# Two-layer hybrid network: FFN, SSD, LRU, gated mixing, latent attention, retention

A Trainium2 kernel in raw Bass, and a series of changes to it. Each change is traced through the code, then its result is given.

The kernel keeps the activations `x` in SBUF and runs loops of `LAYERS` trips over feed-forward blocks and two mixers, while weights arrive as a stream of units. Each unit is loaded by DMA into one of six raw slots and split by ScalarE and VectorE into a high and a low part, `w_h` and `w_l`, which TensorE combines in three matmuls per product. `run_steps` walks a mixer's products step by step and advances side generators twice per step, once for TensorE work and once for the other engines. TensorE, VectorE, ScalarE and Pool each have a lane with a completion semaphore, and marks taken with `sofar()` or returned by an instruction are what another lane waits on. `settled()` hands out the VectorE, ScalarE and Pool marks from the end of an earlier step, `lag` steps back.

## The inputs

The reference program's inputs, by name, type and shape:

~~~text
x: float32 [1, 256, 1024]
ffn1_pre_g: float32 [2, 1024]
ffn1_post_g: float32 [2, 1024]
ffn1_w_gu: float32 [2, 1024, 5632]
ffn1_w_down: float32 [2, 2816, 1024]
mix_pre_g: float32 [2, 1024]
mix_post_g: float32 [2, 1024]
mix_w_in: float32 [2, 1024, 2566]
mix_w_out: float32 [2, 1024, 1024]
lru_conv_w: float32 [2, 4, 384]
lru_conv_b: float32 [2, 384]
lru_w_r: float32 [2, 6, 64, 64]
lru_b_r: float32 [2, 384]
lru_w_i: float32 [2, 6, 64, 64]
lru_b_i: float32 [2, 384]
lru_lambda: float32 [2, 384]
ssd_conv_w: float32 [2, 4, 896]
ssd_conv_b: float32 [2, 896]
ssd_dt_bias: float32 [2, 6]
ssd_a_log: float32 [2, 6]
ssd_d: float32 [2, 6]
ssd_norm_g: float32 [2, 384]
sgu_ln_g: float32 [2, 256]
sgu_ln_b: float32 [2, 256]
sgu_w_s: float32 [2, 4, 128, 128]
sgu_b_s: float32 [2, 4, 128]
ffn2_pre_g: float32 [2, 1024]
ffn2_post_g: float32 [2, 1024]
ffn2_w_gu: float32 [2, 1024, 5632]
ffn2_w_down: float32 [2, 2816, 1024]
positions_2: int32 [1, 256]
ffn1_norm_2: float32 [2, 1024]
ffn1_w_gate_2: float32 [2, 1024, 2816]
ffn1_w_up_2: float32 [2, 1024, 2816]
ffn1_w_down_2: float32 [2, 2816, 1024]
mix_norm_2: float32 [2, 1024]
w_in_2: float32 [2, 1024, 2464]
ret_head_norm_2: float32 [2, 4, 128]
q_lat_norm_2: float32 [2, 256]
w_uq_2: float32 [2, 256, 768]
kv_lat_norm_2: float32 [2, 128]
w_ukv_2: float32 [2, 128, 1024]
qn_nope_2: float32 [2, 64]
qn_rope_2: float32 [2, 32]
kn_nope_2: float32 [2, 64]
kn_rope_2: float32 [2, 32]
w_o_2: float32 [2, 1024, 1024]
ffn2_norm_2: float32 [2, 1024]
ffn2_w_gate_2: float32 [2, 1024, 2816]
ffn2_w_up_2: float32 [2, 1024, 2816]
ffn2_w_down_2: float32 [2, 2816, 1024]
~~~

## The kernel

This version passes the check below. Parts that the changes do not touch are left out, as marked.

~~~python
from contextlib import contextmanager
import numpy as np
import concourse.bass as bass
import concourse.mybir as mybir
from concourse.alu_op_type import AluOpType as ALU
F32 = mybir.dt.float32
F32R = mybir.dt.float32r
I32 = mybir.dt.int32
ACT = mybir.ActivationFunctionType
AX = mybir.AxisListType
ET = mybir.EngineType
P = 128
T = 256
CH = 128
D = 1024
KD = D // P
FF = 2816
KF = FF // P
LAYERS = 2
EPS = 1e-6
RAW_SLOTS = 6
SPLIT_SLOTS = 6
SPLIT_AHEAD = 4
UNITS = 162
JOINT_AHEAD = 2
STREAM = 2 * LAYERS * UNITS + JOINT_AHEAD
LN_HALF = float(np.log(0.5))
LN_MIN = 2.0 ** -60
# ... lines 29 to 38 left out
GAIN_NAMES = ("ffn1_pre", "ffn1_post", "mix_pre", "mix_post", "ffn2_pre", "ffn2_post")
GAIN, GAIN_COLS = columns([(name, KD) for name in GAIN_NAMES])
# ... lines 41 to 49 left out
CONST, CONST_COLS = columns([
# ... lines 51 to 53 left out
def constants():
    c = np.zeros((P, CONST_COLS), np.float32)
    def put(name, a):
        at, n = CONST[name]
        c[:, at:at + n] = np.asarray(a, np.float32).reshape(P, n)
# ... lines 59 to 83 left out
    for name, w in (("inv128", 128), ("inv32", 32)):
        inv = (1.0 / theta ** (np.arange(0, w, 2, dtype=np.float32) / np.float32(w)))
        put(name, np.tile(inv.astype(np.float32), P // (w // 2))[:, None])
# ... lines 87 to 92 left out
    def now(self, ahead=0):
        return (self.n + ahead, tuple(self.turns))
class Turn:
    def __init__(self, register, adds):
        self.register, self.adds = register, adds
class Book:
    def __init__(self, per_turn):
        self.per_turn, self.counts, self.loops = per_turn, [], 0
    @contextmanager
    def loop(self, nc, trips, engines):
        key, self.loops = self.loops, self.loops + 1
        with nc.Fori(0, trips, engines=engines) as i:
            starts = [c.n for c in self.counts]
            for c in self.counts:
                c.turns.append(Turn(i, self.per_turn.get((key, c.name), 1)))
            yield i
            for c, start in zip(self.counts, starts):
                added = c.n - start
                self.per_turn[(key, c.name)] = added
                c.turns.pop()
                c.n = start + trips * added
# ... lines 114 to 120 left out
class Lane:
    def __init__(self, nc, book, engine, name):
        self.engine, self.name = engine, name
        self.sem = nc.alloc_semaphore(f"{name}_done")
# ... lines 125 to 131 left out
    def wait(self, *marks):
        latest = {}
        for sem, (n, turns) in marks:
            known = [m for m in (self.seen.get(sem), latest.get(sem)) if m and m[1] == turns]
            if all(n > m[0] for m in known):
                latest[sem] = (n, turns)
        for sem, mark in latest.items():
            self.engine.wait_ge(sem, value(mark))
        self.seen.update(latest)
    def sofar(self):
        return (self.sem, self.count.now())
def build(nc, aps, per_turn):
    book = Book(per_turn)
    PE = Lane(nc, book, nc.tensor, "pe")
    V = Lane(nc, book, nc.vector, "dve")
    A = Lane(nc, book, nc.scalar, "act")
    G = Lane(nc, book, nc.gpsimd, "pool")
# ... lines 149 to 152 left out
    COMPUTE = (ET.Pool, ET.Activation, ET.PE, ET.DVE)
    def sb(name, shape, dt=F32):
        return nc.alloc_sbuf_tensor(f"sb_{name}", shape, dt)
# ... lines 156 to 177 left out
    acc = nc.alloc_psum_tensor("acc", [P, KD, T], F32)
    ps = [nc.alloc_psum_tensor(f"ps{i}", [P, 512], F32) for i in range(4)]
    ps_gate, ps_up, ps_s, ps_m = ps
    bank = [acc[:, 2 * i:2 * i + 2, :].rearrange("p a t -> p (a t)") for i in range(4)]
    def C(name):
        at, n = CONST[name]
        return const[:, at:at + n]
    ident = C("ident")
    def gain(name):
        at, n = GAIN[name]
        return gain_now[:, at:at + n]
    def table(name):
        nc.scalar.preload_act_table_set(name)
    EXP_LN, SILU, GELU, SIGMOID = ("natural_log_exp_and_others", "silu_and_others",
                                   "gelu_apprx_tanh_and_others", "sigmoid_and_others")
    landed = [nc.alloc_semaphore(f"unit_landed_{s}") for s in range(RAW_SLOTS)]
    high_done, low_done = nc.alloc_semaphore("high_done"), nc.alloc_semaphore("low_done")
    split_of_slot = [Count(f"split_of_slot_{s}", book) for s in range(RAW_SLOTS)]
    splits, used = Count("splits", book), Count("used", book)
    def load(slot, unit):
        nc.sync.dma_start(raw[:, slot, :], aps["stream"][unit]).then_inc(landed[slot], 16)
    x_loaded, table_sem = nc.alloc_semaphore("x_loaded"), nc.alloc_semaphore("tables_loaded")
# ... lines 200 to 208 left out
    for s in range(JOINT_AHEAD):
        nc.sync.wait_ge(low_done, (rounds - 1) * RAW_SLOTS + s + 1)
        load(s, rounds * RAW_SLOTS + s)
    def split_unit(freed=None):
        slot, ring = splits.n % RAW_SLOTS, splits.n % SPLIT_SLOTS
        count = split_of_slot[slot]
        loaded = (landed[slot], count.now(16))
        A.wait(loaded, freed or PE.sofar())
        act(w_h[:, ring, :], raw[:, slot, :], ACT.Copy).then_inc(high_done, 1)
        V.wait((high_done, splits.now(1)))
        tt(w_l[:, ring, :], raw[:, slot, :], w_h[:, ring, :].bitcast(F32),
           ALU.subtract).then_inc(low_done, 1)
        count.n += 16
        splits.n += 1
# ... lines 223 to 230 left out
    def product(out, wh, wl, xh, xl, start, stop):
        mm(out, wh, xh, start=start, stop=False, skip_group_check=True)
        mm(out, wh, xl, start=False, stop=False, skip_group_check=True)
        return lambda: mm(out, wl, xh, start=False, stop=stop, skip_group_check=True)
    def project(out, tiles, ready=(), x_h=xg_h, x_l=xg_l, k_tiles=range(KD)):
        wh, wl = tiles
        last = len(k_tiles) - 1
        for n, k in enumerate(k_tiles):
            if n < len(ready):
                PE.wait(ready[n])
            final = product(out, wh[:, k, :], wl[:, k, :], x_h[:, n, :], x_l[:, n, :],
                            n == 0, n == last)
            if n < last:
                final()
        return PE(final)
    def inverse_rms(out, scratch, sums, n, w, bias=None):
        a = A(act, scratch, sums, ACT.Ln, bias=eps[:, 0:1], scale=1.0 / n, w=w)
        extra = {} if bias is None else {"bias": bias[:, 0:1]}
        return A(act, out, scratch, ACT.Exp, scale=-0.5, w=[a], **extra)
    def sum_squares(out, sq, tiles, w, sums=ones):
        PE.wait(*w)
        for k in range(tiles):
            m = (lambda k=k: mm(out, sums, sq[:, k, :], start=k == 0, stop=k == tiles - 1))
            if k < tiles - 1:
                m()
        return PE(m)
    def pre_norm(g, update):
# ... lines 258 to 270 left out
        return ready, sq
    def statistics(sq):
        v = V(tt, squares[:, 0:4, :], squares[:, 0:4, :], squares[:, 4:8, :], ALU.add, w=[sq])
        return V(tt, squares[:, 0:2, :], squares[:, 0:2, :], squares[:, 2:4, :], ALU.add, w=[v])
    def x_rms(v):
        s = sum_squares(ps_s[:, 0:T], squares, 2, [v])
        return inverse_rms(rms[:, :], rms[:, :], ps_s[:, 0:T], D, [s, V.sofar()])
    def split_two(freed=None):
        for _ in range(2):
            split_unit(freed)
    gate_free, hid_ready = nc.alloc_semaphore("gate_free"), nc.alloc_semaphore("hid_ready")
    gates, downs, hids = Count("gates", book), Count("downs", book), Count("hids", book)
    def scaled_gate(g):
        V.wait(g)
        tt(gate_s[:, :], ps_gate[:, 0:T], rms[:, :], ALU.mult).then_inc(gate_free, 1)
        gates.n += 1
        A.wait((gate_free, gates.now()))
        return A(act, gate_s[:, :], gate_s[:, :], ACT.Silu)
# ... lines 289 to 315 left out
    def ffn(g, update):
        ready, sq = pre_norm(g, update)
        def first_gate_up():
# ... lines 319 to 323 left out
            clear_acc([ready[-1]])
            V.wait(x_rms(v))
            table(SILU)
            silu = scaled_gate(g)
# ... lines 328 to 342 left out
        hh = gate_up(1)
        table(EXP_LN)
        hidden_low(hh, 1)
        down(0, split=False)
        return down(1, split=False)
    def post_norm(ends, g, half):
        v, before = None, V.sofar()
        for i, b in enumerate(bank):
            sq = squares[:, 2 * i:2 * i + 2, :]
            a = A(act, sq, acc[:, 2 * i:2 * i + 2, :], ACT.Square, w=[ends[i], before])
            if i in (1, 2):
                v = V(tt, squares[:, 0:2, :], squares[:, 0:2, :], sq, ALU.add,
                      w=[a] + ([v] if v else []))
        for k, w in ((0, v), (1, v), (6, a), (7, a)):
            s = PE(mm, ps_s[:, 0:T], ones, squares[:, k, :], start=k == 0, stop=k == 7, w=[w])
        def scaled(k):
            A(act, post[:, k, :], acc[:, k, :], ACT.Copy, scale=g[:, k:k + 1], w=[before])
        for k in range(4):
            scaled(k)
        r = inverse_rms(rms[:, :], rms[:, :], ps_s[:, 0:T], D, [s, V.sofar()],
                        ln_half if half else None)
        for k in range(4, KD):
            scaled(k)
        after_scaled = A.sofar()
        def update(i):
            t = slice(2 * i, 2 * i + 2)
            v = V(tt, post[:, t, :], post[:, t, :],
                  rms[:, :].unsqueeze(1).broadcast_to([P, 2, T]), ALU.mult,
                  w=[r if i < 2 else after_scaled])
            return G(gtt, x[:, t, :], x[:, t, :], post[:, t, :], ALU.add, w=[v, a])
        return update
    def add_scaled(ends, scale):
        def update(i):
            t = slice(2 * i, 2 * i + 2)
            return V(stt, x[:, t, :], acc[:, t, :], scale, x[:, t, :], ALU.mult, ALU.add,
                     w=[ends[i]])
        return update
    def as_loaded(i):
        return V.sofar()
    history = []
    def settled():
        return history[0]
    def run_steps(steps, starts, lag):
        running = []
        history[:] = lag * [[V.sofar(), A.sofar(), G.sofar()]]
        after_product = PE.sofar()
        for n, step in enumerate(steps):
            before, leave = after_product, step()
            after_product = PE.sofar()
            running += starts.get(n, ())
            for part in ("TensorE", "others"):
                if part == "others":
                    leave()
                    if n < 2:
                        split_two(before)
                    elif n < len(steps) - 2:
                        split_unit(before)
                running = [w for w in running if next(w, "done") != "done"]
            history[:] = history[1:] + [[V.sofar(), A.sofar(), G.sofar()]]
        assert not running
    def chain(*works):
        for w in works:
            yield from w
    def pause():
        yield
        yield
    def beside(*functions):
        yield
        for f in functions:
            f()
        yield
    late = []
    in_bank = [ps_gate, ps_up, bank[2]]
    free = {}
    def in_tile(b, out, ready=(), stat=None):
        def step():
            tiles = unit(False)
            if b in free:
                PE.wait(free[b])
            m = project(in_bank[b][:, 0:T], tiles, ready)
            def leave(r=()):
                free[b] = V(tt, out, in_bank[b][:, 0:T], rms[:, :], ALU.mult,
                            w=[m, V.sofar(), *r])
            if stat:
                def defer():
                    v = statistics(stat)
                    late.append(lambda: leave([x_rms(v)]))
                return defer
            def leave_with_first():
                if late:
                    late.pop()()
                leave()
            return leave_with_first
        return step
    def out_steps(order):
        ends, split, acc_free = [], {}, []
        def split_tile(n):
            slot, k = n % 2, order[n]
            h = A(act, hid_h[:, slot, :], mix[:, k, :], ACT.Copy,
                  w=[V.sofar(), G.sofar(), split.get(("used", n - 2), PE.sofar())])
            split[n] = V(tt, hid_l[:, slot, :], mix[:, k, :], hid_h[:, slot, :].bitcast(F32),
                         ALU.subtract, w=[h])
        def first():
            yield
            split_tile(0)
        def make(n):
            def step():
                slot = n % 2
                wh, wl = unit(False)
                if n == 0:
                    clear_acc(acc_free + ([free[2]] if 2 in free else []))
                PE.wait(split[n])
                for d in range(KD):
                    final = product(acc[:, d, :], wh[:, d, :], wl[:, d, :], hid_h[:, slot, :],
                                    hid_l[:, slot, :], False, d == KD - 1)
                    if d % 2 and n == KD - 1:
                        ends.append(PE(final))
                    elif d == KD - 1:
                        split["used", n] = PE(final)
                    else:
                        final()
                return (lambda: split_tile(n + 1)) if n < KD - 1 else (lambda: None)
            return step
        def acc_read():
            acc_free.extend([V.sofar(), A.sofar()])
        return [make(n) for n in range(KD)], first, acc_read, ends
# ... lines 469 to 492 left out
    PAD = 3
# ... lines 494 to 517 left out
    norm_r = ret_v
    mla_s, mla_p, mla_pt = carve(2, 384), carve(2, 384), carve(2, 384)
    small = carve(2, 8)
    vz_t = carve(4, 128)
# ... lines 522 to 527 left out
    gains_sem = nc.alloc_semaphore("gains_loaded")
    positions_sem = nc.alloc_semaphore("positions_loaded")
    param_sem = nc.alloc_semaphore("param_loads")
    param_loads = Count("param_loads", book)
    pos_f, turn, part_t = (start_t[:, i, :] for i in range(3))
    pos_i = cos_m[:, :].bitcast(I32)
    nc.scalar.dma_start(all_gain[:, :, :, :], aps["gains"]).then_inc(gains_sem, 16)
    nc.gpsimd.dma_start(pos_i, aps["positions"].to_broadcast([P, T])).then_inc(positions_sem, 16)
    G(nc.gpsimd.memset, zero[:, :].bitcast(F32), 0.0)
    G(nc.gpsimd.memset, ones, 1.0)
    G(nc.gpsimd.memset, eps[:, :], EPS)
    G(nc.gpsimd.memset, ln_half[:, :], LN_HALF)
    G(nc.gpsimd.memset, conv_in[:, :, 0:PAD], 0.0)
    G(nc.gpsimd.tensor_copy, pos_f, pos_i, w=[(positions_sem, (16, ()))])
    tables = (table_sem, (16, ()))
    for lane in (PE, V, A):
        lane.wait((gains_sem, (16, ())), (x_loaded, (16, ())), G.sofar())
    def rotary_angles():
        gts, gtt = nc.gpsimd.tensor_scalar, nc.gpsimd.tensor_tensor
        two_pi = 2.0 * np.pi
        part1 = 6.28125
        part2 = float(np.round((two_pi - part1) * 2.0 ** 20) / 2.0 ** 20)
        part3 = float(two_pi - part1 - part2)
        magic = 1.5 * 2.0 ** 23
        pi_in = float(np.nextafter(np.float32(np.pi), np.float32(0)))
        G.wait(tables)
        g = G.sofar()
        for inv, cos_t, sin_t in (("inv128", cos_r, sin_r), ("inv32", cos_m, sin_m)):
            for out, quarter in ((sin_t, 0.0), (cos_t, 0.25)):
                red = out[:, :]
                g = G(gts, red, pos_f, C(inv)[:, 0:1], None, ALU.mult, w=[g])
                g = G(gts, turn, red, 1.0 / two_pi, quarter, ALU.mult, ALU.add, w=[g])
                g = G(gts, turn, turn, magic, None, ALU.add, w=[g])
                g = G(gts, turn, turn, -magic, None, ALU.add, w=[g])
                for part in (part1, part2, part3):
                    g = G(gts, part_t, turn, -part, None, ALU.mult, w=[g])
                    g = G(gtt, red, red, part_t, ALU.add, w=[g])
                g = G(gts, red, red, quarter * two_pi, None, ALU.add, w=[g])
                g = G(gts, red, red, pi_in, None, ALU.min, w=[g])
                g = G(gts, red, red, -pi_in, None, ALU.max, w=[g])
    rotary_angles()
    for _ in range(JOINT_AHEAD):
        split_unit()
    def next_layer(block, name, layer, cols):
        A.wait(PE.sofar(), V.sofar())
        nc.scalar.dma_start(params[:, 0:cols], aps[name][layer]).then_inc(param_sem, 16)
        param_loads.n += 16
        v = V(vcopy, gain_now[:, :], all_gain[:, block, layer, :], w=[A.sofar(), V.sofar()])
        table(EXP_LN)
        A.wait(v)
    def params_here():
        for lane in (PE, V, A, G):
            lane.wait((param_sem, param_loads.now()), tables)
    def lp(name):
        a, n = P1[name]
        return params[:, a:a + n]
    def conv_taps(tiles, w_all, b_all, first):
        taps = w_all.rearrange("p (i c) -> p i c", i=4)
        marks = {}
        for c in tiles:
            j = c - first
            marks[c] = A(act, conv[:, c, :], conv_in[:, c, 0:T], ACT.Identity,
                         scale=taps[:, 0, j:j + 1], bias=b_all[:, j:j + 1], w=[V.sofar()])
        for i in range(1, 4):
            for c in tiles:
                j = c - first
                marks[c] = V(stt, conv[:, c, :], conv_in[:, c, i:i + T], taps[:, i, j:j + 1],
                             conv[:, c, :], ALU.mult, ALU.add, w=[marks[c]])
        return [marks[c] for c in tiles]
    def by_head(a):
        return a.rearrange("p (h d) -> p h d", h=6)
    def spread(a, n):
        return a.unsqueeze(2).broadcast_to([P, a.shape[1], n])
    dt_tok, cs_tok, ad_tok, dec_tok = (tok[:, i, :] for i in range(4))
    slope, neg_slope = lam_t[:, 2, :], lam_t[:, 3, :]
    def lambda_softplus():
# ... lines 604 to 606 left out
        V(ts, neg_slope, lam_t[:, 1, :], 8.0, None, ALU.mult)
    def ssd_dt():
        for c in range(2):
            p = PE(mm, ps_m[:, 6 * c:6 * c + 6], dt_t[0:6, c * CH:(c + 1) * CH], ident[0:6, 0:6],
                   start=True, stop=True, w=settled())
        yield
        two = [P, 2, 6]
        a = A(act, neg_a[:, :], lp("a_log"), ACT.Exp)
        v = V(tt, dt_tok.rearrange("p (c h) -> p c h", c=2),
              ps_m[:, 0:12].rearrange("p (c h) -> p c h", c=2),
              lp("dt_bias").unsqueeze(1).broadcast_to(two), ALU.add, w=[p])
        v = softplus(dt_tok, dt_tok, [tok[:, i, :] for i in (4, 5, 6)], [v])
        V(stt, ad_tok.rearrange("p (c h) -> p c h", c=2),
          dt_tok.rearrange("p (c h) -> p c h", c=2), -1.0,
          neg_a[:, :].unsqueeze(1).broadcast_to(two), ALU.mult, ALU.mult, w=[v, a])
        yield
    def ssd_decays():
        PE(mm, ps_m[:, 0:12], C("upper"), ad_tok, start=True, stop=True, w=settled())
        p = PE(mm, ps_m[:, 16:22], C("later"), ad_tok[:, 0:6], start=True, stop=True)
        yield
        v = V(vcopy, cs_tok, ps_m[:, 0:12], w=[p])
        A(act, dec_tok[:, 0:6], ps_m[:, 16:22], ACT.Exp, w=[v])
        yield
    head_bank = [(bank[i], T * j) for i in (0, 1, 3) for j in range(2)]
    def ssd_head_decays(heads):
        PE.wait(*settled())
        p = {}
        for h in heads:
            for c in range(2):
                b, at = head_bank[h]
                p[h] = PE(mm, b[:, at + c * CH:at + (c + 1) * CH],
                          ad_tok[:, 6 * c + h:6 * c + h + 1].broadcast_to([P, P]),
                          C("upper"), start=True, stop=True)
        yield
        for h in heads:
            b, at = head_bank[h]
            for c in range(2):
                s = slice(c * CH, (c + 1) * CH)
                A(act, diff[:, h, s], b[:, at + c * CH:at + (c + 1) * CH], ACT.Relu, scale=-1.0,
                  bias=cs_tok[:, 6 * c + h:6 * c + h + 1], w=[p[heads[-1]], V.sofar()])
            A(act, cs_c[:, h, :], b[:, at + CH:at + T], ACT.Exp)
        hs = slice(heads[0], heads[-1] + 1)
        A(act, diff[:, hs, :], diff[:, hs, :], ACT.Exp, scale=-1.0, w=[A.sofar()])
        yield
    def ssd_conv(tile):
        conv_taps([tile], lp("ssd_conv_w"), lp("ssd_conv_b"), 0)
    def ssd_silu(a, b):
        A(act, conv[:, a:b, :], conv[:, a:b, :], ACT.Silu, w=[V.sofar()])
    def ssd_cb():
        for g in range(2):
            for c in range(2):
                s = slice(c * CH, (c + 1) * CH)
                p = PE(mm, ps_m[:, (2 * g + c) * CH:(2 * g + c + 1) * CH], conv[:, g, s],
                       conv[:, 2 + g, s], start=True, stop=True, w=settled())
        for g in range(2):
            p2 = PE(tr, ps_s[:, g * CH:(g + 1) * CH], conv[:, g, 0:CH], ident)
        yield
        V(tt, cb.rearrange("p g (c l) -> p (g c) l", c=2),
          ps_m[:, :].rearrange("p (a l) -> p a l", l=CH),
          C("upper").unsqueeze(1).broadcast_to([P, 4, CH]), ALU.mult, w=[p])
        V(vcopy, b_tok, ps_s[:, 0:T].rearrange("p (a b) -> p a b", b=CH), w=[p2])
        yield
    def all_sofar():
        return [V.sofar(), A.sofar(), PE.sofar()]
    def ssd_decayed(g):
        hs = slice(3 * g, 3 * g + 3)
        G(gtt, cs_c[:, hs, :], cs_c[:, hs, :],
          conv[:, 2 + g, CH:T].unsqueeze(1).broadcast_to([P, 3, CH]), ALU.mult, w=all_sofar())
        G(gtt, diff[:, hs, :], diff[:, hs, :], cb[:, g, :].unsqueeze(1).broadcast_to([P, 3, T]),
          ALU.mult)
    def ssd_x_transposes(c):
# ... lines 678 to 681 left out
        return p
    def ssd_xdt():
        ps_x = [ssd_x_transposes(c) for c in range(2)]
        yield
        for c in range(2):
            v = V(tt, by_head(xdt[:, c, :]), by_head(bank[c][:, 0:384]),
                  spread(dt_tok[:, 6 * c:6 * c + 6], 64), ALU.mult, w=[ps_x[c]])
            if c == 0:
                G(gtt, by_head(xdec), by_head(xdt[:, 0, :]), spread(dec_tok[:, 0:6], 64),
                  ALU.mult, w=[v, A.sofar(), PE.sofar()])
        yield
    def ssd_state():
        for g in range(2):
            p = PE(mm, ps_s[:, 192 * g:192 * g + 192], b_tok[:, g, :],
                   xdec[:, 192 * g:192 * g + 192], start=True, stop=True, w=settled())
        yield
        V(vcopy, state, ps_s[:, 0:384].rearrange("p (g n) -> p g n", g=2), w=[p])
        yield
    def ssd_output(j):
        out = (bank[0], bank[1], bank[3])[j]
        PE.wait(*settled())
        for c in range(2):
            s = slice(c * CH, (c + 1) * CH)
            for h in (2 * j, 2 * j + 1):
                o = out[64 * (h % 2):64 * (h % 2) + 64, s]
                p = PE(mm, o, xdt[:, c, 64 * h:64 * h + 64], diff[:, h, s], start=True,
                       stop=c == 0)
                if c == 1:
                    p = PE(mm, o, state[:, h // 3, 64 * (h % 3):64 * (h % 3) + 64],
                           cs_c[:, h, :], start=False, stop=True)
        yield
        V(stt, mix[:, 3 + j, :], conv[:, 4 + j, :], lp("ssd_d")[:, j:j + 1],
          out[:, 0:T], ALU.mult, ALU.add, w=[p])
        yield
    def ssd_gate():
        G(gtt, mix[:, 3:6, :], mix[:, 3:6, :], z_t, ALU.mult, w=all_sofar())
    def ssd_squares():
        A(act, squares[:, 0:3, :], mix[:, 3:6, :], ACT.Square, w=[G.sofar()])
    def ssd_norm():
        p = sum_squares(ps_s[:, 0:T], squares[:, 0:3, :], 3, settled())
        yield
        r = inverse_rms(squares[:, 3, :], squares[:, 4, :], ps_s[:, 0:T], 384, [p])
        for j in range(3):
            V(stt, mix[:, 3 + j, :], mix[:, 3 + j, :], lp("ssd_norm")[:, j:j + 1],
              squares[:, 3, :], ALU.mult, ALU.mult, w=[r])
        yield
    lru_q = squares[:, 5:8, :]
    def lru_gates():
        PE.wait(*settled())
        gates_of = (("w_r", "lru_b_r", r_t), ("w_i", "lru_b_i", i_t))
        for i, (w_name, _, _) in enumerate(gates_of):
            for j in range(3):
                p = PE(mm, lru_out(i, j), lp(w_name)[:, j * P:(j + 1) * P], conv[:, 7 + j, :],
                       start=True, stop=True)
        yield
        for i, (_, b_name, out) in enumerate(gates_of):
            for j in range(3):
                A(act, out[:, j, :], lru_out(i, j), ACT.Sigmoid, bias=lp(b_name)[:, j:j + 1],
                  w=[p])
        yield
    def lru_out(i, j):
        n = 3 * i + j
        return (bank[0], bank[1], ps_m)[n // 2][:, T * (n % 2):T * (n % 2 + 1)]
    def lru_tanh():
        for j in range(3):
            A(act, lru_q[:, j, :], r_t[:, j, :], ACT.Tanh, scale=neg_slope[:, j:j + 1],
              w=[A.sofar()])
        G(gtt, i_t, i_t, conv[:, 7:10, :], ALU.mult, w=all_sofar())
    def lru_a():
        for j in range(3):
            A(act, a_t[:, j, :], r_t[:, j, :], ACT.Exp, scale=slope[:, j:j + 1])
        A(act, r_t, a_t, ACT.Square, w=[A.sofar()])
    def lru_scale():
        v = V(stt, r_t, r_t, 1.0, lru_q, ALU.add, ALU.mult, w=[A.sofar()])
        v = V(ts, r_t, r_t, LN_MIN, None, ALU.max, w=[v])
        a = A(act, r_t, r_t, ACT.Ln, w=[v])
        A(act, r_t, r_t, ACT.Exp, scale=0.5, w=[a])
    def lru_input():
        G(gtt, i_t, i_t, r_t, ALU.mult, w=all_sofar())
    def lru_scan():
        v = G.sofar()
        for j in range(3):
            V(nc.vector.tensor_tensor_scan, r_t[:, j, :], a_t[:, j, :], i_t[:, j, :], 0.0,
              ALU.mult, ALU.add, w=[v])
    def sgu_weights():
        G(gtt, w_s, lp("w_s").rearrange("p (g t) -> p g t", g=4),
          C("upper").unsqueeze(1).broadcast_to([P, 4, P]), ALU.mult, w=all_sofar())
    def sgu_gelus():
        A(act, v_t, v_t, ACT.Gelu_apprx_tanh, w=[V.sofar()])
        A(act, u_t, u_t, ACT.Gelu_apprx_tanh)
    def sgu_stats():
        for c in range(2):
            for j in range(2):
                p = PE(tr, ps_m[:, (2 * c + j) * P:(2 * c + j + 1) * P],
                       v_t[:, j, c * CH:(c + 1) * CH], ident, w=settled())
        yield
        v = V(vcopy, v_tok, ps_m[:, :].rearrange("p (c f) -> p c f", c=2), w=[p])
        v = [V(nc.vector.bn_stats, ln_stat[:, c, 0:6], v_tok[:, c, :], w=[v]) for c in range(2)]
        V(nc.vector.memset, unread[:, :], 0.0, w=v)
        for c in range(2):
            V(nc.vector.bn_aggr, ln_stat[:, c, 6:8], ln_stat[:, c, 0:6])
        yield
    def sgu_norm():
        inv = ln_stat[:, :, 0:1]
        a = A(act, inv, ln_stat[:, :, 7:8], ACT.Ln, bias=eps[:, 0:1], w=[V.sofar()])
        a = A(act, inv, inv, ACT.Exp, scale=-0.5, w=[a])
        for c in range(2):
# ... lines 789 to 791 left out
            G(gtt, v_tok[:, c, :], v_tok[:, c, :], lp("ln_b"), ALU.add, w=[g])
    def sgu_mix():
        for g in range(4):
            for c in range(2):
                at = T * (g // 2) + c * CH
                p = PE(mm, ps_s[64 * (g % 2):64 * (g % 2) + 64, at:at + CH],
                       v_tok[:, c, 64 * g:64 * g + 64], w_s[:, g, :], start=True, stop=True,
                       w=settled() if g == c == 0 else [])
        yield
        bias = lp("b_s").rearrange("p (j t) -> p j t", j=2)
        v = V(tt, mix[:, 6:8, :].rearrange("p j (c t) -> p j c t", c=2),
              ps_s[:, :].rearrange("p (j c t) -> p j c t", j=2, c=2),
              bias.unsqueeze(2).broadcast_to([P, 2, 2, CH]), ALU.add, w=[p])
        G(gtt, mix[:, 6:8, :], mix[:, 6:8, :], u_t, ALU.mult, w=[v, A.sofar()])
        yield
    def mixer1(update):
# ... lines 808 to 812 left out
        for j in range(3):
            where[9 + j] = conv_in[:, 4 + j, PAD:]
            where[3 + j] = conv_in[:, 7 + j, PAD:]
            where[6 + j], where[j] = z_t[:, j, :], gate_t[:, j, :]
        for j in range(2):
            where[18 + j], where[16 + j] = v_t[:, j, :], u_t[:, j, :]
        steps = [in_tile(n % 3, where[c], ready if n == 0 else (), sq if n == 0 else None)
                 for n, c in enumerate(M1_ORDER)]
        def padding():
            unit(False)
            return lambda: None
        outs, split_first, acc_read, ends = out_steps(OUT1_ORDER)
        steps += [padding, *outs]
        gelu_gate = (lambda: table(GELU),
                     lambda: A(act, gate_t, gate_t, ACT.Gelu_apprx_tanh, w=[V.sofar()]),
                     lambda: G(gtt, mix[:, 0:3, :], r_t, gate_t, ALU.mult, w=all_sofar()))
        starts = {
            0: [beside(params_here, sgu_weights)],
            5: [beside(lambda_softplus)],
            3: [chain(ssd_dt(), pause(), ssd_decays(), pause(), ssd_head_decays([0, 1, 2, 3]),
                      ssd_head_decays([4, 5]))],
            9: [beside(lambda: table(SILU), lambda: ssd_silu(0, 4), lambda: ssd_silu(4, 7))],
            11: [ssd_cb(), ssd_xdt(), beside(lambda: table(GELU), sgu_gelus,
                                             lambda: table(EXP_LN))],
            12: [beside(lambda: ssd_decayed(0), lambda: ssd_decayed(1))],
            13: [ssd_state()],
            15: [ssd_output(0), ssd_output(1), sgu_stats()],
            16: [ssd_output(2), beside(sgu_norm, lambda: table(SIGMOID))],
            17: [lru_gates(), beside(acc_read)],
            18: [sgu_mix(), beside(lru_tanh, lambda: table(SILU),
                                   lambda: A(act, z_t, z_t, ACT.Silu, w=[V.sofar()]))],
            19: [beside(ssd_gate, lambda: table(EXP_LN), lru_a)],
            20: [split_first(), beside(ssd_squares, lru_scale)],
            21: [beside(lru_input)],
            22: [ssd_norm(), beside(lru_scan)],
            23: [beside(*gelu_gate, lambda: table(EXP_LN))],
        }
        for j in range(7):
            starts.setdefault(2 + j, []).insert(0, beside(lambda j=j: ssd_conv(j)))
        for j in range(3):
            starts.setdefault(12 + j, []).append(beside(
                lambda j=j: conv_taps([7 + j], lp("lru_conv_w"), lp("lru_conv_b"), 7)))
        run_steps(steps, starts, 2)
        return ends
    def group_norm(t, n_tiles, sums, n, g, at, banks):
        sq = squares[:, at:at + n_tiles, :]
        yield
        A(act, sq, t, ACT.Square, w=[V.sofar(), PE.sofar()])
        yield
        parts = []
        for i in range(0, n_tiles, 2):
            k = min(2, n_tiles - i)
            b = banks[i // 2][:, 0:k * T]
            p = PE(mm, b, sums, squares[:, at + i:at + i + k, :], start=True, stop=True,
                   w=settled())
            parts.append((i, k, b, p))
        yield
        for i, k, b, p in parts:
            r = inverse_rms(norm_r[:, i:i + k, :], norm_r[:, i:i + k, :],
                            b.rearrange("p (a t) -> p a t", t=T), n, [p, V.sofar()])
            V(stt, t[:, i:i + k, :], t[:, i:i + k, :], g, norm_r[:, i:i + k, :], ALU.mult,
              ALU.mult, w=[r])
        yield
    def rp(name):
        a, n = P2[name]
        return params[:, a:a + n]
# ... lines 879 to 905 left out
    def key_weights():
        G(gtt, kr_w, kr_w, gain("mix_pre").unsqueeze(2).broadcast_to([P, KD, P]), ALU.mult,
          w=all_sofar())
    def rotary_key():
        PE.wait(*settled())
        for k in range(KD - 1):
            mm(bank[0][:, 0:T], kr_w[:, k, :], x[:, k, :], start=k == 0, stop=False)
# ... lines 913 to 920 left out
    def latent_step(which, n):
        def step():
            wh, wl = unit(False)
            PE.wait(*settled())
            for at, ks, out in latent_jobs[which]:
                b = n[0] % 2
                n[0] += 1
                PE.wait(free[b])
                for i in range(2):
                    o = ps[b][:, i * T:(i + 1) * T]
                    for j, k in enumerate(ks):
                        w = at + i * len(ks) + j
                        final = product(o, wh[:, w, :], wl[:, w, :], lat_h[:, k, :],
                                        lat_l[:, k, :], j == 0, j == len(ks) - 1)
                        if i == 0 or j < len(ks) - 1:
                            final()
                p = PE(final)
                norm = norm_lat[:, 0 if ks[0] == 0 else 1, :]
                free[b] = V(tt, out, ps[b][:, :].rearrange("p (a t) -> p a t", t=T),
                            norm.unsqueeze(1).broadcast_to([P, 2, T]), ALU.mult,
                            w=[p, A.sofar()])
            return lambda: None
        return step
    blocks = [(slice(0, 128), slice(0, CH), slice(0, CH)),
              (slice(128, 384), slice(CH, T), slice(0, T))]
    def mla_values():
        for c in range(2):
            for i in range(4):
                p = PE(tr, bank[2 + c][:, i * P:(i + 1) * P], v_m[:, i, c * CH:(c + 1) * CH],
                       ident, w=settled() if i == 0 else [])
        yield
        for c in range(2):
            V(vcopy, vm_tok[:, c, :, :], bank[2 + c].rearrange("p (i d) -> p i d", i=4), w=[p])
        yield
    def mla_head(h):
        i, b = h // 2, 64 * (h % 2)
        ri, rb = h // 4, 32 * (h % 4)
        s_ps, s_t, p_t = bank[h % 2], mla_s[:, h % 2, :], mla_p[:, h % 2, :]
        c_t = small[:, h % 2, :]
        PE.wait(*settled())
        for cols, qs, ks in blocks:
            PE(mm, s_ps[:, cols], q_n[b:b + 64, i, qs], k_n[b:b + 64, i, ks], start=True,
               stop=False)
            p = PE(mm, s_ps[:, cols], q_r[rb:rb + 32, ri, qs], k_r[rb:rb + 32, ks],
                   start=False, stop=True)
        yield
        v = V(stt, s_t, s_ps[:, 0:384], 96 ** -0.5, C("causal"), ALU.mult, ALU.add,
              w=[p, A.sofar()])
        vs = [V(nc.vector.tensor_reduce, c_t[:, n:n + 1], s_t[:, cols], AX.X, ALU.max,
                w=[v]) for n, (cols, _, _) in enumerate(blocks)]
        v = V(ts, c_t[:, 2:4], c_t[:, 0:2], -1.0, None, ALU.mult, w=vs)
        for n, (cols, _, _) in enumerate(blocks):
            a = A(act, p_t[:, cols], s_t[:, cols], ACT.Exp, bias=c_t[:, 2 + n:3 + n],
                  accum_out=c_t[:, 4 + n:5 + n], w=[v, PE.sofar()])
        yield
        yield
        v = V(nc.vector.reciprocal, c_t[:, 6:8], c_t[:, 4:6], w=[a])
        for n, (cols, _, _) in enumerate(blocks):
            A(act, p_t[:, cols], p_t[:, cols], ACT.Copy, scale=c_t[:, 6 + n:7 + n], w=[v])
        yield
        for n in range(3):
            p = PE(tr, bank[2][:, n * P:(n + 1) * P], p_t[:, n * P:(n + 1) * P], ident,
                   w=settled() if n == 0 else [])
        yield
        V(vcopy, mla_pt[:, h % 2, :], bank[2][:, 0:384], w=[p])
        yield
        o = bank[3][b:b + 64, :]
        val, pt = vm_tok[:, :, i, b:b + 64], mla_pt[:, h % 2, :]
        PE(mm, o[:, 0:CH], val[:, 0, :], pt[:, 0:P], start=True, stop=True, w=settled())
        PE(mm, o[:, CH:T], val[:, 0, :], pt[:, P:2 * P], start=True, stop=False)
        p = PE(mm, o[:, CH:T], val[:, 1, :], pt[:, 2 * P:3 * P], start=False, stop=True)
        yield
        if h % 2:
            V(vcopy, mix[:, 4 + i, :], bank[3][:, 0:T], w=[p])
    def retention_values():
        for c in range(2):
            for h in range(4):
                p = PE(tr, (ps_s, ps_m)[c][:, h * P:(h + 1) * P],
                       ret_v[:, h, c * CH:(c + 1) * CH], ident,
                       w=settled() if h == 0 else [])
        yield
        for c in range(2):
            v = V(vcopy, vr_tok[:, c, :, :],
                  (ps_s, ps_m)[c][:, :].rearrange("p (i d) -> p i d", i=4), w=[p])
        V(tt, vz_t, vr_tok[:, 0, :, :], C("zeta").unsqueeze(2).broadcast_to([P, 4, P]),
          ALU.mult, w=[v])
        yield
    def retention_states():
        for h in range(4):
            p = PE(tr, ps_s[:, h * P:(h + 1) * P], ret_k[:, h, 0:CH], ident,
                   w=settled() if h == 0 else [])
        yield
        V(vcopy, kt_t, ps_s[:, :].rearrange("p (i d) -> p i d", i=4), w=[p])
        yield
        for h in range(4):
            p = PE(mm, ps_s[:, h * P:(h + 1) * P], kt_t[:, h, :], vz_t[:, h, :], start=True,
                   stop=True, w=settled() if h == 0 else [])
        yield
        V(vcopy, kv_t, ps_s[:, :].rearrange("p (i d) -> p i d", i=4), w=[p])
        yield
    def retention_heads(h, out_bank, small_bank):
# ... lines 1022 to 1037 left out
        o = out_bank
        PE.wait(*settled())
        for g in (h, h + 1):
            at = T * (g - h)
# ... lines 1042 to 1058 left out
    def mixer2(update):
# ... lines 1060 to 1082 left out
        def rope_r(t, i, b):
            return rope(t[:, i:i + 2, :], 2, C("rot128"), cos_r, sin_r, b)
        k_r1 = k_r.unsqueeze(1)
        starts = {
            0: [beside(params_here, key_weights)],
            2: [chain(beside(latent_norms), latent_rms())],
            4: [rotary_key()],
            5: [group_norm(k_r1, 1, C("sum32"), 32, rp("kn_rope"), 4, [ps_m])],
            6: [group_norm(q_n, 4, C("sum64"), 64, rp("qn_nope"), 0, bank[0:2])],
            7: [group_norm(k_n, 4, C("sum64"), 64, rp("kn_nope"), 4, bank[2:4])],
            8: [chain(group_norm(q_r, 2, C("sum32"), 32, rp("qn_rope"), 0, [ps_m]),
                      rope(q_r, 2, C("rot32"), cos_m, sin_m, ps_s)),
                rope(k_r1, 1, C("rot32"), cos_m, sin_m, ps_s)],
            9: [mla_values()],
            10: [beside(silu_gate)],
            14: [retention_values()],
            16: [rope_r(ret_k, 0, ps_m)],
            18: [rope_r(ret_k, 2, ps_m)],
            19: [retention_states()],
            20: [rope_r(ret_q, 0, ps_m)],
            21: [split_first(), beside(acc_read), retention_heads(0, ps_gate, ps_m[:, :])],
            22: [rope_r(ret_q, 2, ps_s)],
            23: [retention_heads(2, ps_up, ps_s[:, :])],
        }
        for h in range(8):
            starts.setdefault(11 + h, []).append(mla_head(h))
        run_steps(steps, starts, 1)
        return ends
    with book.loop(nc, LAYERS, COMPUTE) as layer:
        next_layer(0, "params1", layer, P1_COLS)
        ends = ffn(gain("ffn1_pre"), as_loaded)
        ends = mixer1(post_norm(ends, gain("ffn1_post"), True))
        ends = ffn(gain("ffn2_pre"), post_norm(ends, gain("mix_post"), False))
        update = post_norm(ends, gain("ffn2_post"), True)
        for i in range(4):
            update(i)
# ... lines 1119 to 1130 left out
    out_sem = nc.alloc_semaphore("out_stored")
# ... lines 1132 to 1134 left out
def unit_of(w):
    return w.reshape(8, P, P).transpose(1, 0, 2).reshape(P, 8 * P)
def pad(w, n=P):
    return np.concatenate([w, np.zeros((w.shape[0], n - w.shape[1]), w.dtype)], 1)
# ... lines 1139 to 1188 left out
def by_tile(v):
    return v.reshape(-1, P).T
# ... lines 1191 to 1203 left out
        def put(name, v):
            at, n = P1[name]
            out[l][:v.shape[0], at:at + n] = v.reshape(v.shape[0], n)
        def by_tap(w, order):
            return w.reshape(4, -1, P)[:, order].transpose(2, 0, 1).reshape(P, -1)
# ... lines 1209 to 1232 left out
def params2(a):
    out = np.zeros((LAYERS, P, P2_COLS), np.float32)
    for l in range(LAYERS):
        def put(name, v):
            at, n = P2[name]
            out[l][:, at:at + n] = v.reshape(P, n)
# ... lines 1239 to 1241 left out
        for name in ("qn_nope", "qn_rope", "kn_nope", "kn_rope"):
            v = a[name + "_2"][l]
            put(name, np.tile(v, P // v.shape[0])[:, None])
        put("w_kr", unit_of(np.tile(a["w_in_2"][l][:, 19 * P:19 * P + 32], (1, 4))))
    return out
SHAPES = {"x": (P, KD, T), "stream": (STREAM, P, 8 * P), "params1": (LAYERS, P, P1_COLS),
          "params2": (LAYERS, P, P2_COLS), "const": (P, CONST_COLS),
          "gains": (P, 2, LAYERS, GAIN_COLS)}
def declare(nc):
    aps = {n: nc.dram_tensor(n, s, F32, kind="ExternalInput").ap() for n, s in SHAPES.items()}
    aps["positions"] = nc.dram_tensor("positions", (1, T), I32, kind="ExternalInput").ap()
    aps["out"] = nc.dram_tensor("out", (P, KD, T), F32, kind="ExternalOutput").ap()
    return aps
# ... lines 1255 to 1271 left out
~~~

## The check

Each version is built for the chip and then run in the instruction-level simulator with its race detector on. The run must end, and the outputs must be finite and agree with the reference within bounds. A version can fail by a data race (a PSUM bank conflict among them), a semaphore race, a deadlock, NaN or inf, wrong values, a read of memory that it has not written, or a refusal by the build. The simulator fills memory that was never written with NaN and refuses most reads of bytes that still belong to an earlier tile.

## Change 1, to the kernel above

~~~diff
--- before.py
+++ after.py
@@ -411,7 +411,6 @@
         for f in functions:
             f()
         yield
-    late = []
     in_bank = [ps_gate, ps_up, bank[2]]
     free = {}
     def in_tile(b, out, ready=(), stat=None):
@@ -420,19 +419,10 @@
             if b in free:
                 PE.wait(free[b])
             m = project(in_bank[b][:, 0:T], tiles, ready)
-            def leave(r=()):
-                free[b] = V(tt, out, in_bank[b][:, 0:T], rms[:, :], ALU.mult,
-                            w=[m, V.sofar(), *r])
-            if stat:
-                def defer():
-                    v = statistics(stat)
-                    late.append(lambda: leave([x_rms(v)]))
-                return defer
-            def leave_with_first():
-                if late:
-                    late.pop()()
-                leave()
-            return leave_with_first
+            def leave():
+                r = [statistics(stat)] if stat else []
+                free[b] = V(tt, out, in_bank[b][:, 0:T], rms[:, :], ALU.mult, w=[m, V.sofar(), *r])
+            return leave
         return step
     def out_steps(order):
         ends, split, acc_free = [], {}, []
~~~

The diff removes the deferred first `leave` and the `late` list, so that every tile leaves its bank in its own step and the first one waits on `statistics(stat)`. Two things are to be checked: whether each `free[b]` covers the read of `in_bank[b]` before `project` writes that bank again, and whether `rms` holds the inverse root mean square of the current `x` when `leave` multiplies by it.

`leave` reads `in_bank[b]` and stores its V mark in `free[b]`. In `mixer1` tiles take banks as `n % 3`, so step 3 is the first to reuse the bank of step 0, and `in_tile` runs `PE.wait(free[b])` before that `project`. The first `leave` now runs within step 0, three steps ahead of the reuse. The banks are covered.

`statistics(stat)` is two V additions that fold eight tiles of `squares` into `squares[:, 0:2, :]`. The sum across partitions and the `Ln` and `Exp` that write `rms` belong to `x_rms`, and the removed `late.append(lambda: leave([x_rms(v)]))` was what called it for these tiles. In `mixer1(post_norm(ends, gain("ffn1_post"), True))` the preceding write of `rms` is the `inverse_rms` of `post_norm`, taken over `acc`, the feed-forward output, with the `ln_half` bias.

`leave` therefore multiplies every projected tile of `mixer1` by half the inverse root mean square of the feed-forward output, not by that of the updated `x`. All waits are satisfied and `rms` is initialised, but the factor is wrong, and nonlinear functions such as `ACT.Silu` and `ACT.Sigmoid` follow it.

Verdict: it gives wrong values.

Result: the version gave wrong values.

~~~text
output 0 (1, 256, 1024): relative error 3.602e+00 (under 2e-2 is asked for); farthest at (0, 94, 251): 937.6043701171875 for 29.48723602294922
~~~

## Change 2, to the kernel above

~~~diff
--- before.py
+++ after.py
@@ -350,28 +350,23 @@
         for i, b in enumerate(bank):
             sq = squares[:, 2 * i:2 * i + 2, :]
             a = A(act, sq, acc[:, 2 * i:2 * i + 2, :], ACT.Square, w=[ends[i], before])
-            if i in (1, 2):
+            if i:
                 v = V(tt, squares[:, 0:2, :], squares[:, 0:2, :], sq, ALU.add,
                       w=[a] + ([v] if v else []))
-        for k, w in ((0, v), (1, v), (6, a), (7, a)):
-            s = PE(mm, ps_s[:, 0:T], ones, squares[:, k, :], start=k == 0, stop=k == 7, w=[w])
-        def scaled(k):
-            A(act, post[:, k, :], acc[:, k, :], ACT.Copy, scale=g[:, k:k + 1], w=[before])
-        for k in range(4):
-            scaled(k)
+        s = sum_squares(ps_s[:, 0:T], squares, 2, [v])
         r = inverse_rms(rms[:, :], rms[:, :], ps_s[:, 0:T], D, [s, V.sofar()],
                         ln_half if half else None)
-        for k in range(4, KD):
-            scaled(k)
-        after_scaled = A.sofar()
         def update(i):
             t = slice(2 * i, 2 * i + 2)
-            v = V(tt, post[:, t, :], post[:, t, :],
-                  rms[:, :].unsqueeze(1).broadcast_to([P, 2, T]), ALU.mult,
-                  w=[r if i < 2 else after_scaled])
-            return G(gtt, x[:, t, :], x[:, t, :], post[:, t, :], ALU.add, w=[v, a])
+            m = V(tt, post[:, t, :], acc[:, t, :], rms[:, :].unsqueeze(1).broadcast_to([P, 2, T]),
+                  ALU.mult, w=[r])
+            for k in (2 * i, 2 * i + 1):
+                m = V(stt, x[:, k, :], post[:, k, :], g[:, k:k + 1], x[:, k, :],
+                      ALU.mult, ALU.add, w=[m])
+            return m
         return update
     def add_scaled(ends, scale):
+        table(EXP_LN)
         def update(i):
             t = slice(2 * i, 2 * i + 2)
             return V(stt, x[:, t, :], acc[:, t, :], scale, x[:, t, :], ALU.mult, ALU.add,
@@ -393,10 +388,7 @@
             for part in ("TensorE", "others"):
                 if part == "others":
                     leave()
-                    if n < 2:
-                        split_two(before)
-                    elif n < len(steps) - 2:
-                        split_unit(before)
+                    split_unit(before)
                 running = [w for w in running if next(w, "done") != "done"]
             history[:] = history[1:] + [[V.sofar(), A.sofar(), G.sofar()]]
         assert not running
~~~

The diff folds all the squares into two tiles on V, moves the gain and the update of `x` to V straight from `acc`, adds `table(EXP_LN)`, and splits one unit per step. Two things are to be checked: whether later writers of `acc` and readers of `x` wait for `update`'s V instructions, and whether each unit is split before its product, into a `w_h`/`w_l` slot no longer read.

`update(i)` issues three V instructions: one reads `acc[:, t, :]` behind `r`, then two `stt` write `x`, each behind the previous mark. It returns the last mark. The Trainium skill's "PSUM — Partial Sum Buffer" page calls VectorE's queue strict FIFO, so that mark also covers the read of `acc`. `r` follows the PE sum, which follows additions for `i` = 1, 2, 3, so all eight tiles are summed. `acc_read` takes `V.sofar()` before a mixer clears `acc`; `pre_norm` receives the returned mark, and the `clear_acc([ready[-1]])` of `ffn` and the `ready` waits in step 0 of `mixer1` stand on what it returns; after the closing `update(i)` calls, `as_loaded` returns `V.sofar()`, which now counts the writes of `x`.

For L steps the old splits number 2 + 2 + (L − 4) = L, and the new ones L. `JOINT_AHEAD` units, two, are split on entry. At step n the product takes unit n while units through n + 1 are split. Unit n + 2 then goes into ring slot (n + 2) % 6, last used by unit n − 4. `before` covers PE through step n − 1, and V writes `w_l` only after `high_done`. `table(EXP_LN)` selects the set that `inverse_rms` uses.

Verdict: it passes the check.

Result: the version passed the check.

## Change 3, to the kernel above

~~~diff
--- before.py
+++ after.py
@@ -382,7 +382,12 @@
     history = []
     def settled():
         return history[0]
-    def run_steps(steps, starts, lag):
+    def step_splits(n, steps, before):
+        if n < 2:
+            split_two(before)
+        elif n < steps - 2:
+            split_unit(before)
+    def run_steps(steps, starts, lag, splits_first):
         running = []
         history[:] = lag * [[V.sofar(), A.sofar(), G.sofar()]]
         after_product = PE.sofar()
@@ -393,11 +398,11 @@
             for part in ("TensorE", "others"):
                 if part == "others":
                     leave()
-                    if n < 2:
-                        split_two(before)
-                    elif n < len(steps) - 2:
-                        split_unit(before)
+                    if splits_first:
+                        step_splits(n, len(steps), before)
                 running = [w for w in running if next(w, "done") != "done"]
+            if not splits_first:
+                step_splits(n, len(steps), before)
             history[:] = history[1:] + [[V.sofar(), A.sofar(), G.sofar()]]
         assert not running
     def chain(*works):
@@ -852,7 +857,7 @@
         for j in range(3):
             starts.setdefault(12 + j, []).append(beside(
                 lambda j=j: conv_taps([7 + j], lp("lru_conv_w"), lp("lru_conv_b"), 7)))
-        run_steps(steps, starts, 2)
+        run_steps(steps, starts, lag=2, splits_first=True)
         return ends
     def group_norm(t, n_tiles, sums, n, g, at, banks):
         sq = squares[:, at:at + n_tiles, :]
@@ -952,12 +957,13 @@
         for c in range(2):
             V(vcopy, vm_tok[:, c, :, :], bank[2 + c].rearrange("p (i d) -> p i d", i=4), w=[p])
         yield
+    scored, turned, left = {}, {}, {}
     def mla_head(h):
         i, b = h // 2, 64 * (h % 2)
         ri, rb = h // 4, 32 * (h % 4)
         s_ps, s_t, p_t = bank[h % 2], mla_s[:, h % 2, :], mla_p[:, h % 2, :]
         c_t = small[:, h % 2, :]
-        PE.wait(*settled())
+        PE.wait(*(settled() if h == 0 else []), *([scored[h - 2]] if h > 1 else []))
         for cols, qs, ks in blocks:
             PE(mm, s_ps[:, cols], q_n[b:b + 64, i, qs], k_n[b:b + 64, i, ks], start=True,
                stop=False)
@@ -966,6 +972,7 @@
         yield
         v = V(stt, s_t, s_ps[:, 0:384], 96 ** -0.5, C("causal"), ALU.mult, ALU.add,
               w=[p, A.sofar()])
+        scored[h] = v
         vs = [V(nc.vector.tensor_reduce, c_t[:, n:n + 1], s_t[:, cols], AX.X, ALU.max,
                 w=[v]) for n, (cols, _, _) in enumerate(blocks)]
         v = V(ts, c_t[:, 2:4], c_t[:, 0:2], -1.0, None, ALU.mult, w=vs)
@@ -976,22 +983,23 @@
         yield
         v = V(nc.vector.reciprocal, c_t[:, 6:8], c_t[:, 4:6], w=[a])
         for n, (cols, _, _) in enumerate(blocks):
-            A(act, p_t[:, cols], p_t[:, cols], ACT.Copy, scale=c_t[:, 6 + n:7 + n], w=[v])
+            a = A(act, p_t[:, cols], p_t[:, cols], ACT.Copy, scale=c_t[:, 6 + n:7 + n], w=[v])
         yield
         for n in range(3):
             p = PE(tr, bank[2][:, n * P:(n + 1) * P], p_t[:, n * P:(n + 1) * P], ident,
-                   w=settled() if n == 0 else [])
-        yield
-        V(vcopy, mla_pt[:, h % 2, :], bank[2][:, 0:384], w=[p])
+                   w=[a, turned.get(h - 1, a)])
+        yield
+        turned[h] = V(vcopy, mla_pt[:, h % 2, :], bank[2][:, 0:384], w=[p])
         yield
         o = bank[3][b:b + 64, :]
         val, pt = vm_tok[:, :, i, b:b + 64], mla_pt[:, h % 2, :]
-        PE(mm, o[:, 0:CH], val[:, 0, :], pt[:, 0:P], start=True, stop=True, w=settled())
+        PE(mm, o[:, 0:CH], val[:, 0, :], pt[:, 0:P], start=True, stop=True,
+           w=[turned[h], *([left[h - 1]] if h - 1 in left else [])])
         PE(mm, o[:, CH:T], val[:, 0, :], pt[:, P:2 * P], start=True, stop=False)
         p = PE(mm, o[:, CH:T], val[:, 1, :], pt[:, 2 * P:3 * P], start=False, stop=True)
         yield
         if h % 2:
-            V(vcopy, mix[:, 4 + i, :], bank[3][:, 0:T], w=[p])
+            left[h] = V(vcopy, mix[:, 4 + i, :], bank[3][:, 0:T], w=[p])
     def retention_values():
         for c in range(2):
             for h in range(4):
@@ -1105,8 +1113,8 @@
             23: [retention_heads(2, ps_up, ps_s[:, :])],
         }
         for h in range(8):
-            starts.setdefault(11 + h, []).append(mla_head(h))
-        run_steps(steps, starts, 1)
+            starts.setdefault(11 + h, []).insert(0, mla_head(h))
+        run_steps(steps, starts, lag=1, splits_first=False)
         return ends
     with book.loop(nc, LAYERS, COMPUTE) as layer:
         next_layer(0, "params1", layer, P1_COLS)
~~~

The diff gives `mla_head` its own marks `scored`, `turned` and `left` in place of most `settled()` waits, starts heads first in their step, and places `mixer2`'s splits after the other work. Two things are to be checked: whether those marks cover every read of `bank[0]` to `bank[3]` before a head overwrites it, and whether heads after the first find `q_n`, `k_n`, `q_r` and `k_r` complete.

Head h starts at step 11 + h: scores that step, transposes at 13 + h, product at 14 + h. Scores overwrite `bank[h % 2]` behind `scored[h - 2]`, the `stt` that read it. Head 0 waits on `settled()`, the end of step 10, past `group_norm` reading `bank[0:2]` in step 7 and `mla_values` emptying `bank[2]` and `bank[3]` in step 9. Head 1's matmuls stand behind that wait on PE, where the Trainium skill's "PSUM — Partial Sum Buffer" page has matmuls start in program order. Transposes wait on `a` and `turned[h - 1]`, from step 12 + h. The product waits on `turned[h]` and, for even h from 2, `left[h - 1]`; an odd head follows its even partner's wait.

`group_norm` of `q_n` and `k_n` finishes in steps 7 and 8. For `q_r`, its four yields fill steps 8 and 9, and `rope` is entered in step 10; `k_r` enters `rope` in step 8. Head 0 already read both behind the end of step 10, and every later head queues behind the same wait. The moved splits keep `before` and remain ahead of the next step.

Verdict: it passes the check.

Result: the version passed the check.

## Change 4, on top of change 3

~~~diff
--- before.py
+++ after.py
@@ -747,15 +747,15 @@
     def lru_out(i, j):
         n = 3 * i + j
         return (bank[0], bank[1], ps_m)[n // 2][:, T * (n % 2):T * (n % 2 + 1)]
-    def lru_tanh():
+    def lru_a():
         for j in range(3):
             A(act, lru_q[:, j, :], r_t[:, j, :], ACT.Tanh, scale=neg_slope[:, j:j + 1],
               w=[A.sofar()])
-        G(gtt, i_t, i_t, conv[:, 7:10, :], ALU.mult, w=all_sofar())
-    def lru_a():
+        table(EXP_LN)
         for j in range(3):
             A(act, a_t[:, j, :], r_t[:, j, :], ACT.Exp, scale=slope[:, j:j + 1])
-        A(act, r_t, a_t, ACT.Square, w=[A.sofar()])
+        a = A(act, r_t, a_t, ACT.Square, w=[A.sofar()])
+        G(gtt, i_t, i_t, conv[:, 7:10, :], ALU.mult, w=all_sofar())
     def lru_scale():
         v = V(stt, r_t, r_t, 1.0, lru_q, ALU.add, ALU.mult, w=[A.sofar()])
         v = V(ts, r_t, r_t, LN_MIN, None, ALU.max, w=[v])
@@ -834,23 +834,27 @@
         starts = {
             0: [beside(params_here, sgu_weights)],
             5: [beside(lambda_softplus)],
-            3: [chain(ssd_dt(), pause(), ssd_decays(), pause(), ssd_head_decays([0, 1, 2, 3]),
+            2: [chain(ssd_dt(), pause(), ssd_decays(), pause(), ssd_head_decays([0, 1, 2, 3]),
                       ssd_head_decays([4, 5]))],
-            9: [beside(lambda: table(SILU), lambda: ssd_silu(0, 4), lambda: ssd_silu(4, 7))],
-            11: [ssd_cb(), ssd_xdt(), beside(lambda: table(GELU), sgu_gelus,
-                                             lambda: table(EXP_LN))],
-            12: [beside(lambda: ssd_decayed(0), lambda: ssd_decayed(1))],
-            13: [ssd_state()],
-            15: [ssd_output(0), ssd_output(1), sgu_stats()],
-            16: [ssd_output(2), beside(sgu_norm, lambda: table(SIGMOID))],
+            8: [beside(lambda: table(SILU), lambda: ssd_silu(0, 4))],
+            9: [beside(lambda: ssd_silu(4, 7))],
+            10: [ssd_cb()],
+            11: [ssd_xdt(), beside(lambda: table(GELU), sgu_gelus,
+                        lambda: table(EXP_LN), lambda: ssd_decayed(0))],
+            12: [beside(lambda: ssd_decayed(1))],
+            13: [ssd_state(), sgu_stats()],
+            14: [beside(sgu_norm, lambda: table(SIGMOID))],
+            15: [ssd_output(0), ssd_output(1)],
+            16: [ssd_output(2), sgu_mix()],
             17: [lru_gates(), beside(acc_read)],
-            18: [sgu_mix(), beside(lru_tanh, lambda: table(SILU),
-                                   lambda: A(act, z_t, z_t, ACT.Silu, w=[V.sofar()]))],
-            19: [beside(ssd_gate, lambda: table(EXP_LN), lru_a)],
-            20: [split_first(), beside(ssd_squares, lru_scale)],
-            21: [beside(lru_input)],
-            22: [ssd_norm(), beside(lru_scan)],
-            23: [beside(*gelu_gate, lambda: table(EXP_LN))],
+            18: [beside(lru_a)],
+            19: [beside(lru_scale)],
+            20: [split_first(), beside(lru_input, lambda: table(SILU),
+                        lambda: A(act, z_t, z_t, ACT.Silu, w=[V.sofar()]), ssd_gate,
+                        lambda: table(EXP_LN))],
+            21: [beside(lru_scan)],
+            22: [ssd_norm()],
+            23: [beside(*gelu_gate)],
         }
         for j in range(7):
             starts.setdefault(2 + j, []).insert(0, beside(lambda j=j: ssd_conv(j)))
~~~

The diff merges `lru_tanh` into `lru_a` and reschedules `mixer1`'s side work, with new steps for the SSD, SGU and LRU parts and their table loads. Two things are to be checked: whether `settled()` at step 2 covers the write of `dt_t` that `ssd_dt` reads, and whether `squares[:, 0:3, :]` holds the squares of the gated `mix[:, 3:6, :]` when `ssd_norm` sums it.

`ssd_dt` now starts at step 2, and its first part issues matmuls on `dt_t` with `w=settled()`. With `lag=2`, `history[0]` at step 2 holds the marks from the end of step 0. Step 0 of `mixer1` has `stat`, so it returns `defer`, which runs `statistics` and puts the bank's `leave` in `late`. `leave_with_first` of step 1 pops it, then leaves its own tile. Tiles 0 and 1 thus both leave in step 1, and later tiles later still.

No write of a projected tile precedes the end-of-step-0 mark, so `settled()` cannot cover the one into `dt_t`. Step 2's own projection adds no cover: bank 2 is not yet in `free`, `ready` is empty, and unit 2 was split in step 0. The V multiplication also waits for ScalarE to make `rms`, while PE is free to read `dt_t`. Read and write are unordered.

A second fault lies at the other place: `ssd_squares` has been dropped from `starts`, so `ssd_norm` would sum `squares[:, 0:3, :]` without squares of the gated `mix[:, 3:6, :]`. That belongs to step 22, long after the race between steps 1 and 2.

Verdict: it fails with a data race.

Result: the version failed with a data race.

~~~text
RaceCondition: Single-core race (core 0)
WRITE(sb_scratch) without proper synchronization with prior op READ(sb_scratch) which is PE instruction #1669, but this WRITE is only synchronized with PE instructions through #1644.
Prior Instruction I-1450 :  PE Matmult wait:S[pool_done]>=R[PE_tmp_1447] out=[dt.float32@ps3_set:[[512, 128], [1, 6]]] in=[dt.float32@sb_const_set:[[2310, 6], [1, 6]], dt.float32@sb_scratch_set+7710:[[15376, 6], [1, 128]]] start_tensor_calc=True stop_tensor_calc=True tile_size=(32, 128) tile_position=(0, 0)  update:S[pe_done]++1
Current Instruction I-1395 : DVE TensorTensor wait:S[act_done]>=R[DVE_tmp_1392] out=[dt.float32@sb_scratch_set+7710:[[15376, 128], [1, 256]]] in=[dt.float32@ps0_set:[[512, 128], [1, 256]], dt.float32@sb_rms_set:[[256, 128], [1, 256]]] op=AluOpType.mult  update:S[dve_done]++1
~~~

## Change 5, on top of change 3

~~~diff
--- before.py
+++ after.py
@@ -987,14 +987,13 @@
         yield
         for n in range(3):
             p = PE(tr, bank[2][:, n * P:(n + 1) * P], p_t[:, n * P:(n + 1) * P], ident,
-                   w=[a, turned.get(h - 1, a)])
-        yield
-        turned[h] = V(vcopy, mla_pt[:, h % 2, :], bank[2][:, 0:384], w=[p])
+                   w=settled() if n == 0 else [])
+        yield
+        V(vcopy, mla_pt[:, h % 2, :], bank[2][:, 0:384], w=[p])
         yield
         o = bank[3][b:b + 64, :]
         val, pt = vm_tok[:, :, i, b:b + 64], mla_pt[:, h % 2, :]
-        PE(mm, o[:, 0:CH], val[:, 0, :], pt[:, 0:P], start=True, stop=True,
-           w=[turned[h], *([left[h - 1]] if h - 1 in left else [])])
+        PE(mm, o[:, 0:CH], val[:, 0, :], pt[:, 0:P], start=True, stop=True, w=settled())
         PE(mm, o[:, CH:T], val[:, 0, :], pt[:, P:2 * P], start=True, stop=False)
         p = PE(mm, o[:, CH:T], val[:, 1, :], pt[:, 2 * P:3 * P], start=False, stop=True)
         yield
~~~

The diff puts `settled()` back as the wait before `mla_head`'s transposes and its value product, in place of `a`, `turned` and `left`. Two things are to be checked: whether `settled()` at the transposes covers the scaling of `p_t` and the previous head's copy out of `bank[2]`, and whether at the product it covers the write of `mla_pt` and the preceding odd head's copy out of `bank[3]`.

`mixer2` runs with `lag=1`, so `history[0]` in step s holds the V, A and G marks from the end of step s − 1, taken after that step's splits. Head h starts at step 11 + h and each step advances it twice. Its `ACT.Copy` scaling of `p_t` is issued in step 12 + h, and so is head h − 1's V copy out of `bank[2]`. The transposes come in the first part of step 13 + h, where `settled()` is the end of step 12 + h, so it includes both. The wait sits on `n == 0`, and the other two transposes follow it on PE.

The copy into `mla_pt[:, h % 2, :]` is issued in step 13 + h. For even h from 2, odd head h − 1 started at step 10 + h and copies `bank[3]` out in its fourth step, also 13 + h. The product of head h comes in step 14 + h, where `settled()` ends at step 13 + h and covers both. For h = 2 these are a product in step 16 and copies in step 15. An odd head writes the other 64 partitions behind its even partner's wait.

Verdict: it passes the check.

Result: the version passed the check.
